# Peeling the first trip out of the stream and tile loops in the cached-attention, RWKV and output phases

A Trainium2 kernel in raw Bass, reviewed for correctness before it was run.

## The reference

~~~python
import jax, jax.numpy as jnp
from jax import lax
import numpy as np
D_MODEL = 1024
BATCH = 1
SEQ = 2048
DEPTH = 1
DEC_BATCH = 8
DEC_SEQ = 16
PAST_LEN = 256
CHUNK = 64
LEFT_CHUNKS = 8
LEFT_CONTEXT = LEFT_CHUNKS * CHUNK
MIX_WIDTH = D_MODEL
HEAD_DIM = 64
ATT_WIDTH = MIX_WIDTH // 2
RWKV_WIDTH = MIX_WIDTH - ATT_WIDTH
ATT_HEADS = ATT_WIDTH // HEAD_DIM
RWKV_HEADS = RWKV_WIDTH // HEAD_DIM
MAX_REL_DIST = 128
DECAY_LORA = 64
ICLR_LORA = 64
RMS_EPS = 1e-6
GN_EPS = 64e-5
ATT_COLS = 4 * ATT_WIDTH
RWKV_SHIFT_COLS = 3 * RWKV_WIDTH + DECAY_LORA + ICLR_LORA
IN_COLS = ATT_COLS + RWKV_SHIFT_COLS + RWKV_WIDTH
kernel_name = 'hymba_chunkattn_rwkv7_stream_step'
F32 = jnp.float32
def rms_norm(x, g):
    xf = x.astype(F32)
    y = xf * lax.rsqrt(jnp.mean(xf * xf, axis=-1, keepdims=True) + RMS_EPS)
    return (y * g.astype(F32)).astype(x.dtype)
def rel_bias(table, q_pos, k_pos):
    rel = jnp.clip(q_pos[:, None] - k_pos[None, :], -MAX_REL_DIST, MAX_REL_DIST) + MAX_REL_DIST
    return table.astype(F32)[:, rel]
def split_projection(proj):
    att = proj[..., :ATT_COLS]
    rcols = proj[..., ATT_COLS:ATT_COLS + RWKV_SHIFT_COLS]
    g_r = proj[..., ATT_COLS + RWKV_SHIFT_COLS:]
    return att, rcols, g_r
def attn_qkv(att, q_gain, k_gain):
    B, T, _ = att.shape
    q, k, v, g = jnp.split(att, 4, axis=-1)
    q = rms_norm(q.reshape(B, T, ATT_HEADS, HEAD_DIM), q_gain)
    k = rms_norm(k.reshape(B, T, ATT_HEADS, HEAD_DIM), k_gain)
    v = v.reshape(B, T, ATT_HEADS, HEAD_DIM)
    return q, k, v, g
def chunk_band_attention(q, k, v, table):
    B, T, H, Dh = q.shape
    nc = T // CHUNK
    pad = ((0, 0), (LEFT_CONTEXT, 0), (0, 0), (0, 0))
    kp = jnp.pad(k, pad).reshape(B, nc + LEFT_CHUNKS, CHUNK, H, Dh)
    vp = jnp.pad(v, pad).reshape(B, nc + LEFT_CHUNKS, CHUNK, H, Dh)
    kb = jnp.concatenate([kp[:, j:j + nc] for j in range(LEFT_CHUNKS + 1)], axis=2)
    vb = jnp.concatenate([vp[:, j:j + nc] for j in range(LEFT_CHUNKS + 1)], axis=2)
    qc = q.reshape(B, nc, CHUNK, H, Dh)
    s = jnp.einsum('bnqhd,bnkhd->bnhqk', qc.astype(F32), kb.astype(F32)) * (Dh ** -0.5)
    q_off = jnp.arange(CHUNK, dtype=jnp.int32)
    k_off = jnp.arange((LEFT_CHUNKS + 1) * CHUNK, dtype=jnp.int32) - LEFT_CONTEXT
    s = s + rel_bias(table, q_off, k_off)[None, None]
    valid = (jnp.arange(nc, dtype=jnp.int32)[:, None] * CHUNK + k_off[None, :]) >= 0
    s = jnp.where(valid[None, :, None, None, :], s, jnp.finfo(F32).min)
    p = jax.nn.softmax(s, axis=-1)
    o = jnp.einsum('bnhqk,bnkhd->bnqhd', p, vb.astype(F32))
    return o.reshape(B, T, H * Dh)
def cached_band_attention(q, k_new, v_new, cache_k, cache_v, table):
    B, Tn, H, Dh = q.shape
    W = cache_k.shape[2]
    kc = jnp.concatenate([cache_k.astype(F32), k_new.transpose(0, 2, 1, 3).astype(F32)], axis=2)
    vc = jnp.concatenate([cache_v.astype(F32), v_new.transpose(0, 2, 1, 3).astype(F32)], axis=2)
    s = jnp.einsum('bqhd,bhkd->bhqk', q.astype(F32), kc) * (Dh ** -0.5)
    q_off = jnp.arange(Tn, dtype=jnp.int32)
    k_off = jnp.arange(W + Tn, dtype=jnp.int32) - W
    s = s + rel_bias(table, q_off, k_off)[None]
    p = jax.nn.softmax(s, axis=-1)
    o = jnp.einsum('bhqk,bhkd->bqhd', p, vc)
    return o.reshape(B, Tn, H * Dh)
def wkv_scan(r, decay, k, v, kk, a, state0):
    def step(S, inp):
        r_t, w_t, k_t, v_t, kk_t, a_t = inp
        sa = jnp.einsum('bhij,bhj->bhi', S, -kk_t)
        S = (S * w_t[:, :, None, :] + sa[..., None] * (kk_t * a_t)[:, :, None, :]
             + v_t[..., None] * k_t[:, :, None, :])
        y = jnp.einsum('bhij,bhj->bhi', S, r_t)
        return S, y
    xs = tuple(jnp.moveaxis(t, 1, 0) for t in (r, decay, k, v, kk, a))
    S, ys = lax.scan(step, state0.astype(F32), xs)
    return jnp.moveaxis(ys, 0, 1), S
def rwkv_branch(cur, prev, state0, g, mix, w0, w_up, a0, a_up, k_k, k_a, r_k, gn_g, gn_b):
    B, T, _ = cur.shape
    xs = cur + (prev - cur) * mix
    r, k, v, wd, ad = jnp.split(xs, [RWKV_WIDTH, 2 * RWKV_WIDTH, 3 * RWKV_WIDTH,
                                     3 * RWKV_WIDTH + DECAY_LORA], axis=-1)
    w = -jax.nn.softplus(-(w0 + jnp.tanh(wd) @ w_up).astype(F32)) - 0.5
    decay = jnp.exp(-jnp.exp(w))
    a = jax.nn.sigmoid((a0 + ad @ a_up).astype(F32))
    heads = lambda t: t.astype(F32).reshape(B, T, RWKV_HEADS, HEAD_DIM)
    kk = heads(k * k_k)
    kk = kk * lax.rsqrt(jnp.maximum(jnp.sum(kk * kk, axis=-1, keepdims=True), 1e-24))
    k = k.astype(F32) * (1.0 + (a - 1.0) * k_a.astype(F32))
    r, k, v, a, decay = heads(r), heads(k), heads(v), heads(a), heads(decay)
    y, S = wkv_scan(r, decay, k, v, kk, a, state0)
    mu = jnp.mean(y, axis=-1, keepdims=True)
    var = jnp.mean(jnp.square(y - mu), axis=-1, keepdims=True)
    y = ((y - mu) * lax.rsqrt(var + GN_EPS)).reshape(B, T, RWKV_WIDTH) * gn_g.astype(F32) + gn_b.astype(F32)
    y = y + (jnp.sum(r * k * r_k.astype(F32), axis=-1, keepdims=True) * v).reshape(B, T, RWKV_WIDTH)
    return y * jax.nn.silu(g.astype(F32)), S
def merge_out(o_a, g_a, o_r, w_out, dtype):
    z = jnp.concatenate([o_a * jax.nn.silu(g_a.astype(F32)), o_r], axis=-1)
    return (z.astype(dtype) @ w_out).astype(dtype)
def setup_inputs(seed: int = 0) -> dict:
    key = jax.random.key(seed)
    ks = jax.random.split(key, 24)
    n = lambda i, shape: jax.random.normal(ks[i], shape, F32)
    win = min(LEFT_CONTEXT, PAST_LEN)
    return {
        'x_prompt': n(0, (BATCH, SEQ, D_MODEL)),
        'x_sample': n(1, (DEC_BATCH, DEC_SEQ, D_MODEL)),
        'cache_attn_k': n(2, (DEPTH, DEC_BATCH, ATT_HEADS, win, HEAD_DIM)),
        'cache_attn_v': n(3, (DEPTH, DEC_BATCH, ATT_HEADS, win, HEAD_DIM)),
        'state_rwkv_wkv': 0.1 * n(4, (DEPTH, DEC_BATCH, RWKV_HEADS, HEAD_DIM, HEAD_DIM)),
        'state_rwkv_shift': n(5, (DEPTH, DEC_BATCH, 1, RWKV_SHIFT_COLS)),
        'norm_gain': 1.0 + 0.05 * n(6, (DEPTH, D_MODEL)),
        'w_in': n(7, (DEPTH, D_MODEL, IN_COLS)) * D_MODEL ** -0.5,
        'q_norm_gain': 1.0 + 0.05 * n(8, (DEPTH, HEAD_DIM)),
        'k_norm_gain': 1.0 + 0.05 * n(9, (DEPTH, HEAD_DIM)),
        'rel_pos_bias': 0.1 * n(10, (DEPTH, ATT_HEADS, 2 * MAX_REL_DIST + 1)),
        'shift_mix': jax.random.uniform(ks[11], (DEPTH, RWKV_SHIFT_COLS), F32),
        'decay_base': jax.random.uniform(ks[12], (DEPTH, RWKV_WIDTH), F32, -6.0, -1.0),
        'decay_lora_up': 0.1 * n(13, (DEPTH, DECAY_LORA, RWKV_WIDTH)),
        'iclr_base': 0.1 * n(14, (DEPTH, RWKV_WIDTH)),
        'iclr_lora_up': n(15, (DEPTH, ICLR_LORA, RWKV_WIDTH)) * ICLR_LORA ** -0.5,
        'key_remove_scale': 0.85 + 0.05 * n(16, (DEPTH, RWKV_WIDTH)),
        'key_iclr_scale': 1.0 + 0.05 * n(17, (DEPTH, RWKV_WIDTH)),
        'bonus_scale': 0.1 * n(18, (DEPTH, RWKV_HEADS, HEAD_DIM)),
        'out_norm_gain': 1.0 + 0.05 * n(19, (DEPTH, RWKV_WIDTH)),
        'out_norm_bias': 0.01 * n(20, (DEPTH, RWKV_WIDTH)),
        'w_out': n(21, (DEPTH, MIX_WIDTH, D_MODEL)) * MIX_WIDTH ** -0.5,
    }
def reference(x_prompt, x_sample, cache_attn_k, cache_attn_v, state_rwkv_wkv, state_rwkv_shift,
              norm_gain, w_in, q_norm_gain, k_norm_gain, rel_pos_bias, shift_mix,
              decay_base, decay_lora_up, iclr_base, iclr_lora_up, key_remove_scale,
              key_iclr_scale, bonus_scale, out_norm_gain, out_norm_bias, w_out):
    h_p, h_s = x_prompt, x_sample
    kp_l, vp_l, ks_l, vs_l, sp_l, ss_l, shp_l, shs_l = [], [], [], [], [], [], [], []
    for l in range(DEPTH):
        rw = (shift_mix[l], decay_base[l], decay_lora_up[l], iclr_base[l], iclr_lora_up[l],
              key_remove_scale[l], key_iclr_scale[l], bonus_scale[l], out_norm_gain[l], out_norm_bias[l])
        B, T, _ = h_p.shape
        proj = rms_norm(h_p, norm_gain[l]) @ w_in[l]
        att, rcols, g_r = split_projection(proj)
        q, k, v, g_a = attn_qkv(att, q_norm_gain[l], k_norm_gain[l])
        o_a = chunk_band_attention(q, k, v, rel_pos_bias[l])
        prev = jnp.concatenate([jnp.zeros_like(rcols[:, :1]), rcols[:, :-1]], axis=1)
        o_r, S_p = rwkv_branch(rcols, prev, jnp.zeros((B, RWKV_HEADS, HEAD_DIM, HEAD_DIM), F32), g_r, *rw)
        h_p = h_p + merge_out(o_a, g_a, o_r, w_out[l], h_p.dtype)
        win = min(LEFT_CONTEXT, T)
        kp_l.append(k[:, T - win:].transpose(0, 2, 1, 3))
        vp_l.append(v[:, T - win:].transpose(0, 2, 1, 3))
        sp_l.append(S_p)
        shp_l.append(rcols[:, -1:])
        proj = rms_norm(h_s, norm_gain[l]) @ w_in[l]
        att, rcols, g_r = split_projection(proj)
        q, k, v, g_a = attn_qkv(att, q_norm_gain[l], k_norm_gain[l])
        o_a = cached_band_attention(q, k, v, cache_attn_k[l], cache_attn_v[l], rel_pos_bias[l])
        prev = jnp.concatenate([state_rwkv_shift[l].astype(rcols.dtype), rcols[:, :-1]], axis=1)
        o_r, S_s = rwkv_branch(rcols, prev, state_rwkv_wkv[l], g_r, *rw)
        h_s = h_s + merge_out(o_a, g_a, o_r, w_out[l], h_s.dtype)
        ks_l.append(k.transpose(0, 2, 1, 3))
        vs_l.append(v.transpose(0, 2, 1, 3))
        ss_l.append(S_s)
        shs_l.append(rcols[:, -1:])
    return (h_p, h_s, jnp.stack(kp_l), jnp.stack(vp_l), jnp.stack(ks_l), jnp.stack(vs_l),
            jnp.stack(sp_l), jnp.stack(ss_l), jnp.stack(shp_l), jnp.stack(shs_l))
_drawn_inputs = setup_inputs
def setup_inputs(seed=0):
    import zlib
    import numpy as np
    out = dict(_drawn_inputs(seed))
    spreads = {}
    factors = {'q_norm_gain': 8.0, 'rel_pos_bias': 8.0, 'out_norm_gain': 3.085, 'out_norm_bias': 23.124}
    for name, (base, spread) in spreads.items():
        noise = np.random.default_rng([zlib.crc32(name.encode()), seed]).standard_normal(out[name].shape)
        drawn = base * np.exp(spread * noise) if base else spread * noise
        out[name] = __import__('jax').numpy.asarray(drawn.astype(out[name].dtype))
    for name, factor in factors.items():
        out[name] = (out[name] * factor).astype(out[name].dtype)
    return out
~~~

## The kernel before

This version passed the check below.

Parts that the change does not touch are left out, as marked.

~~~python
from contextlib import ExitStack
import concourse.bass as bass
from concourse import mybir
F32 = mybir.dt.float32
F32R = mybir.dt.float32r
ACT = mybir.ActivationFunctionType
ALU = mybir.AluOpType
AX_X = mybir.AxisListType.X
P = 128
D = 1024
KT = D // P
HD = 64
H = 8
PAIRS = H // 2
AW = H * HD
TILES = 16
DEC = TILES
NS, SL = 8, 16
PAST = 256
SLOTS = 5
WIN = SLOTS * P
NEAR = 2 * P
FAR = WIN - NEAR
MAXREL = 128
CH = 64
MASKED = -3.0e38
SCALE = HD ** -0.5
EPS = 1e-6
SHIFT_COLS = 3 * AW + 128
ACT_TABLES = "natural_log_exp_and_others"
def wait(eng, sem, value):
    if isinstance(value, int) and value <= 0:
        return
    eng.wait_ge(sem, value)
def t_known(t):
    return isinstance(t, int)
def rows_of(dram, width):
    return dram.rearrange("b s d -> (b s) d")
def prompt_steps(eng, step):
    for t in range(4):
        step(t, t % 2)
    with eng.Fori(4, 12, 2) as t:
        step(t, 0)
        step(t + 1, 1)
    for t in range(12, TILES):
        step(t, t % 2)
def clear_semaphores(nc, held):
    with nc.Block() as block:
        @block.gpsimd
        def _(pool):
            for sem in held:
                pool.sem_clear(sem)
def attention_phase(nc, io):
    with ExitStack() as ctx:
        def sb(name, shape, dt=F32):
            return ctx.enter_context(nc.sbuf_tensor(name, shape, dt))
        held = []
        def sem(name):
            held.append(ctx.enter_context(nc.semaphore(name)))
            return held[-1]
        QKV = 3 * AW
# ... lines 62 to 88 left out
        ps_proj = [ctx.enter_context(nc.psum_tensor(f"a_ps_proj{i}", [P, 512], F32)) for i in range(2)]
        ps_score = [ctx.enter_context(nc.psum_tensor(f"a_ps_score{i}", [P, 1024], F32)) for i in range(2)]
        ps_turn = ctx.enter_context(nc.psum_tensor("a_ps_turn", [P, 512], F32))
        ps_out = ctx.enter_context(nc.psum_tensor("a_ps_out", [P, 512], F32))
# ... lines 93 to 106 left out
        qk_turned, qkT_ready, shifted = sem("a_qk_turned"), sem("a_qkT_ready"), sem("a_shifted")
        score_ready, biased, max_ready = sem("a_score_ready"), sem("a_biased"), sem("a_max_ready")
        p_ready, p_turned, pT_ready, pv_done = sem("a_p_ready"), sem("a_p_turned"), sem("a_pT_ready"), sem("a_pv_done")
        inv_ready, out_ready, out_stored = sem("a_inv_ready"), sem("a_out_ready"), sem("a_out_stored")
        kv_stored = sem("a_kv_stored")
# ... lines 112 to 117 left out
        WB = QKV // P
        PAR = [0]
# ... lines 120 to 128 left out
        def _(sp):
# ... lines 130 to 183 left out
            sp.wait_ge(kv_stored, 16 * (2 * 4 + 2 * NS + 3))
            sp.wait_ge(xT_stored, 16 * (TILES + 1))
            sp.wait_ge(out_stored, 16 * TILES)
        @block.gpsimd
        def _(pool):
# ... lines 189 to 206 left out
            def step(t, u):
                if not t_known(t) or t < TILES - 1:
                    split_lo(t + 2, u)
                apply_gain(t + 1)
            prompt_steps(pool, step)
        @block.scalar
        def _(act):
# ... lines 214 to 235 left out
            def read_v(n, u):
                act.wait_ge(proj_ready, 3 * n + 3)
                wait(act, pv_done, H * (n - 1))
                wait(act, shifted, 2 * (n - 1))
                nc.scalar.activation(v[u][:, SLOTS - 1, :], ps_proj[u][:], ACT.Copy).then_inc(proj_read, 1)
# ... lines 241 to 251 left out
            def read_qT(n):
                act.wait_ge(qk_turned, 2 * n + 1)
                wait(act, score_ready, H * n)
                nc.scalar.activation(qT[:], ps_turn[:].rearrange("p (g n) -> p g n", g=PAIRS), ACT.Copy).then_inc(qkT_ready, 1)
            def read_kT(n, u):
# ... lines 257 to 266 left out
            def read_pT(t, h, lo):
                act.wait_ge(p_turned, H * t + h + 1)
                wait(act, pv_done, H * t + h - 1)
                nc.scalar.activation(pT[h % 2][:, lo * P:WIN], ps_score[h % 2][:, lo * P:WIN], ACT.Copy).then_inc(pT_ready, 1)
            norm_stats(0, 0)
            split_hi(0, 0)
# ... lines 273 to 285 left out
            def step(t, u):
                PAR[0] = 1 - u
                lo = first_slot(t)
                more = not t_known(t) or t < TILES - 1
                for h in range(H):
                    if h >= 1:
# ... lines 292 to 310 left out
        def _(dve):
# ... lines 312 to 328 left out
            def bias_and_max(t, h, lo):
                dve.wait_ge(score_ready, H * t + h + 1)
                wait(dve, p_turned, H * t + h - 1)
                s, out = ps_score[h % 2], probs[h % 2]
                if lo * P < FAR:
# ... lines 334 to 336 left out
                nc.vector.scalar_tensor_tensor(out=out[:, near:WIN], in0=s[:, near:WIN], scalar=SCALE,
                                               in1=near_bias[:, h, near - FAR:NEAR], op0=ALU.mult,
                                               op1=ALU.add).then_inc(biased, 1)
                dve.wait_ge(biased, H * t + h + 1)
                nc.vector.tensor_reduce(neg_max[h % 2], out[:, lo * P:WIN], AX_X, ALU.max,
                                        negate=True).then_inc(max_ready, 1)
            def shift_window(n, u):
                lo = first_slot(n)
                dve.wait_ge(qkT_ready, 2 * n)
                wait(dve, score_ready, H * (n - 1))
                wait(dve, shifted, 2 * (n - 1))
                nc.vector.tensor_copy(kT[u][:, :, lo * P:FAR + P], kT[1 - u][:, :, (lo + 1) * P:WIN]).then_inc(shifted, 1)
                dve.wait_ge(proj_read, 3 * n)
                wait(dve, pv_done, H * (n - 1))
                nc.vector.tensor_copy(v[u][:, lo:SLOTS - 1, :], v[1 - u][:, lo + 1:SLOTS, :]).then_inc(shifted, 1)
            nc.vector.memset(eps, EPS).then_inc(eps_ready, 1)
# ... lines 353 to 379 left out
            def step(t, u):
                lo = first_slot(t)
                more = not t_known(t) or t < TILES - 1
                for h in range(H):
                    bias_and_max(t, h, lo)
# ... lines 385 to 396 left out
                dve.wait_ge(inv_ready, t + 1)
                dve.wait_ge(pv_done, H * (t + 1))
                wait(dve, out_stored, 16 * t)
                inv = row_inv.rearrange("p (h o) -> p h o", o=1).broadcast_to([P, H, HD])
# ... lines 401 to 404 left out
        def _(pe):
# ... lines 406 to 439 left out
            def scores(t, u, h, lo):
                c, o = h // 2, HD * (h % 2)
                if h == 0:
                    pe.wait_ge(qkT_ready, 2 * t + 2)
                    wait(pe, shifted, 2 * t - 1)
                wait(pe, pT_ready, H * t + h - 1)
                for a, b in ((lo * P, 512), (512, WIN)):
                    if a < b:
                        mm = nc.tensor.matmul(ps_score[h % 2][:, a:b], qT[o:o + HD, c, :], kT[u][o:o + HD, c, a:b],
                                              start=True, stop=True)
                mm.then_inc(score_ready, 1)
            def turn_probs(t, h, lo):
                pe.wait_ge(p_ready, H * t + h + 1)
                for s in range(lo, SLOTS):
                    last = nc.tensor.transpose(ps_score[h % 2][:, s * P:(s + 1) * P], probs[h % 2][:, s * P:(s + 1) * P],
                                               ident[:])
                last.then_inc(p_turned, 1)
            def weigh_values(t, u, h, lo):
                pe.wait_ge(pT_ready, H * t + h + 1)
                if h == 0:
                    wait(pe, out_ready, t)
                    wait(pe, shifted, 2 * t)
                    pe.wait_ge(proj_read, 3 * (t + 1))
                for s in range(lo, SLOTS):
                    mm = nc.tensor.matmul(ps_out[:, h * HD:(h + 1) * HD], pT[h % 2][:, s * P:(s + 1) * P],
                                          v[u][:, s, h * HD:(h + 1) * HD], start=(s == lo), stop=(s == SLOTS - 1))
                mm.then_inc(pv_done, 1)
            pe.wait_ge(ident_ready, 1)
            for n in (0, 1):
# ... lines 469 to 474 left out
            def step(t, u):
                lo = first_slot(t)
                more = not t_known(t) or t < TILES - 1
                ahead = projection(t + 1, 1 - u)
                def fill(n):
# ... lines 480 to 497 left out
def cached_attention_phase(nc, io):
    with ExitStack() as ctx:
        def sb(name, shape, dt=F32):
            return ctx.enter_context(nc.sbuf_tensor(name, shape, dt))
        held = []
        def sem(name):
            held.append(ctx.enter_context(nc.semaphore(name)))
            return held[-1]
        DK = PAST // P
        DW = PAST + P
        BW = DW + P - SL
        G2 = 2 * SL
        k_c = [sb(f"c_k{i}", [P, DK, AW]) for i in range(2)]
        v_c = [sb(f"c_v{i}", [P, DK, AW]) for i in range(2)]
        kcT = [sb(f"c_kT{i}", [P, DK, PAIRS, P]) for i in range(2)]
        q_blocks = [sb(f"c_q{i}", [P, PAIRS, 2, SL]) for i in range(2)]
        qT, knT, v_n = sb("c_qT", [P, PAIRS, P]), sb("c_knT", [P, PAIRS, P]), sb("c_vn", [P, AW])
        bias = sb("c_bias", [P, BW])
        probs = [sb(f"c_probs{i}", [P, DW]) for i in range(2)]
        pT = [sb(f"c_pT{i}", [P, DK + 1, P]) for i in range(2)]
        oT, o_tok = sb("c_oT", [P, PAIRS, P]), sb("c_o", [P, AW])
        ident = sb("c_ident", [P, P])
        small = sb("c_small", [P, 8])
        ps_k = ctx.enter_context(nc.psum_tensor("c_ps_k", [P, DK * AW], F32))
        ps_s = [ctx.enter_context(nc.psum_tensor(f"c_ps_s{i}", [P, 512], F32)) for i in range(2)]
        ps_p = [ctx.enter_context(nc.psum_tensor(f"c_ps_p{i}", [P, 512], F32)) for i in range(2)]
        ps_o = [ctx.enter_context(nc.psum_tensor(f"c_ps_o{i}", [P, 512], F32)) for i in range(2)]
        new_loaded, bias_loaded = sem("c_new_loaded"), sem("c_bias_loaded")
        kv_loaded = [sem(f"c_kv_loaded{i}") for i in range(2)]
        ident_zero, ident_ready, bias_masked, q_zero = sem("c_ident_zero"), sem("c_ident_ready"), sem("c_bias_masked"), sem("c_q_zero")
        q_ready, k_turned, kcT_ready = sem("c_q_ready"), sem("c_k_turned"), sem("c_kcT_ready")
        score_ready, biased, max_ready, p_exp = sem("c_score_ready"), sem("c_biased"), sem("c_max_ready"), sem("c_p_exp")
        inv_ready, p_ready, p_turned, pT_ready = sem("c_inv_ready"), sem("c_p_ready"), sem("c_p_turned"), sem("c_pT_ready")
        pv_done, oT_ready, o_turned, o_ready, o_stored = sem("c_pv_done"), sem("c_oT_ready"), sem("c_o_turned"), sem("c_o_ready"), sem("c_o_stored")
        ctx.callback(clear_semaphores, nc, held)
        block = ctx.enter_context(nc.Block())
        def streams(eng, first, second):
            with eng.Fori(0, NS // 2) as i:
                for half in (first, second):
                    half(i * 2, 0)
                    half(i * 2 + 1, 1)
        @block.sync
        def _(sp):
            sp.dma_start(qT[:], io["qT_new"]).then_inc(new_loaded, 16)
            sp.dma_start(knT[:], io["kT_new"]).then_inc(new_loaded, 16)
            sp.dma_start(v_n[:], io["v_new"]).then_inc(new_loaded, 16)
            rev = io["rev_table"].tensor
            sp.wait_ge(bias_masked, 1)
            for h in range(H):
                rows = slice(h * SL, (h + 1) * SL)
                sp.dma_start(bias[rows, 0:P], bass.AP(rev, h * P * 3 * P, [[0, SL], [1, P]])).then_inc(bias_loaded, 16)
                sp.dma_start(bias[rows, P:PAST], bass.AP(rev, h * P * 3 * P + P - 1, [[3 * P - 1, SL], [1, P]])).then_inc(bias_loaded, 16)
                sp.dma_start(bias[rows, DW - SL:DW], bass.AP(rev, h * P * 3 * P + PAST - 1, [[3 * P - 1, SL], [1, SL]])).then_inc(bias_loaded, 16)
            def load(b, u):
                sp.wait_ge(pv_done, b - u)
                for s in range(DK):
                    for buf, cache in ((k_c, "cache_attn_k"), (v_c, "cache_attn_v")):
                        src = io[cache][0, bass.ds(b, 1), :, s * P:(s + 1) * P, :].rearrange("o h s d -> s (o h) d")
                        sp.dma_start(buf[u][:, s, :].rearrange("p (h d) -> p h d", h=H), src).then_inc(kv_loaded[u], 16)
            streams(sp, load, lambda b, u: None)
            sp.wait_ge(o_ready, 1)
            sp.dma_start(io["o_att"][DEC * P:(DEC + 1) * P, :], o_tok[:]).then_inc(o_stored, 16)
            sp.wait_ge(o_stored, 16)
        @block.gpsimd
        def _(pool):
            nc.gpsimd.memset(bias[:], MASKED).then_inc(bias_masked, 1)
            nc.gpsimd.memset(q_blocks[0][:], 0.0).then_inc(q_zero, 1)
            nc.gpsimd.memset(q_blocks[1][:], 0.0).then_inc(q_zero, 1)
            nc.gpsimd.memset(ident[:], 0.0).then_inc(ident_zero, 1)
            pool.wait_ge(ident_zero, 1)
            nc.gpsimd.affine_select(out=ident[:], in_=ident[:], compare_op=ALU.not_equal, fill=1.0, base=0,
                                    pattern=[[-1, P]], channel_multiplier=1).then_inc(ident_ready, 1)
        @block.scalar
        def _(act):
            act.preload_act_table_set(ACT_TABLES)
            def keys_and_exp(b, u):
                act.wait_ge(k_turned, b + 1)
                act.wait_ge(score_ready, b - u)
                nc.scalar.activation(kcT[u][:], ps_k[:].rearrange("p (s c n) -> p s c n", s=DK, c=PAIRS),
                                     ACT.Copy).then_inc(kcT_ready, 1)
                act.wait_ge(max_ready, b + 1)
                nc.scalar.activation(probs[u][:], probs[u][:], ACT.Exp, bias=small[:, u:u + 1],
                                     accum_out=small[:, 2 + u:3 + u]).then_inc(p_exp, 1)
            def read_pT(b, u):
                act.wait_ge(p_turned, b + 1)
                act.wait_ge(pv_done, b - u)
                nc.scalar.activation(pT[u][:], ps_p[u][:, 0:DW].rearrange("p (s n) -> p s n", n=P),
                                     ACT.Copy).then_inc(pT_ready, 1)
            streams(act, keys_and_exp, read_pT)
            act.wait_ge(o_turned, 1)
            nc.scalar.activation(o_tok[:], ps_p[0][:], ACT.Copy).then_inc(o_ready, 1)
        @block.vector
        def _(dve):
            dve.wait_ge(new_loaded, 48)
            dve.wait_ge(q_zero, 2)
            dve.wait_ge(bias_loaded, 16 * 3 * H)
            def queries_and_max(b, u):
                dve.wait_ge(score_ready, b - u)
                for i in range(2):
                    nc.vector.tensor_copy(q_blocks[u][i * HD:(i + 1) * HD, :, i, :],
                                          qT[i * HD:(i + 1) * HD, :, bass.ds(b * SL, SL)]).then_inc(q_ready, 1)
                dve.wait_ge(score_ready, b + 1)
                dve.wait_ge(p_turned, b - u)
                nc.vector.scalar_tensor_tensor(out=probs[u][:, 0:PAST], in0=ps_s[u][:, 0:PAST], scalar=SCALE,
                                               in1=bias[:, 0:PAST], op0=ALU.mult, op1=ALU.add)
                nc.vector.scalar_tensor_tensor(out=probs[u][:, PAST:DW], in0=ps_s[u][:, PAST:DW], scalar=SCALE,
                                               in1=bias[:, bass.ds(DW - SL - b * SL, P)], op0=ALU.mult,
                                               op1=ALU.add).then_inc(biased, 1)
                dve.wait_ge(biased, b + 1)
                nc.vector.tensor_reduce(small[:, u:u + 1], probs[u][:], AX_X, ALU.max, negate=True).then_inc(max_ready, 1)
            def normalise_and_keep(b, u):
                dve.wait_ge(p_exp, b + 1)
                nc.vector.reciprocal(small[:, 4 + u:5 + u], small[:, 2 + u:3 + u]).then_inc(inv_ready, 1)
                dve.wait_ge(inv_ready, b + 1)
                nc.vector.tensor_scalar(probs[u][:], probs[u][:], small[:, 4 + u:5 + u], None, ALU.mult).then_inc(p_ready, 1)
                dve.wait_ge(pv_done, b + 1)
                for i in range(2):
                    half = slice(i * HD, (i + 1) * HD)
                    src = ps_o[u][half, 0:P].rearrange("p (c i q) -> p c i q", c=PAIRS, i=2)[:, :, i, :]
                    nc.vector.tensor_copy(oT[half, :, bass.ds(b * SL, SL)], src).then_inc(oT_ready, 1)
            streams(dve, queries_and_max, normalise_and_keep)
        @block.tensor
        def _(pe):
            pe.wait_ge(ident_ready, 1)
            pe.wait_ge(new_loaded, 48)
            def turn_and_score(b, u):
                pe.wait_ge(kv_loaded[u], 32 * b + (64 - 32 * u))
                pe.wait_ge(kcT_ready, b)
                for s in range(DK):
                    for c in range(PAIRS):
                        last = nc.tensor.transpose(ps_k[:, (s * PAIRS + c) * P:(s * PAIRS + c + 1) * P],
                                                   k_c[u][:, s, c * P:(c + 1) * P], ident[:])
                last.then_inc(k_turned, 1)
                pe.wait_ge(q_ready, 2 * b + 2)
                pe.wait_ge(biased, b - u)
                pe.wait_ge(kcT_ready, b + 1)
                for c in range(PAIRS):
                    lhs = q_blocks[u][:, c, :, :].rearrange("p i q -> p (i q)")
                    nc.tensor.matmul(ps_s[u][c * G2:(c + 1) * G2, 0:PAST], lhs, kcT[u][:, :, c, :], start=True, stop=True)
                    last = nc.tensor.matmul(ps_s[u][c * G2:(c + 1) * G2, PAST:DW], lhs, knT[:, c, :], start=True, stop=True)
                last.then_inc(score_ready, 1)
            def turn_and_weigh(b, u):
                pe.wait_ge(pT_ready, b - u)
                pe.wait_ge(p_ready, b + 1)
                for s in range(DK + 1):
                    last = nc.tensor.transpose(ps_p[u][:, s * P:(s + 1) * P], probs[u][:, s * P:(s + 1) * P], ident[:])
                last.then_inc(p_turned, 1)
                pe.wait_ge(oT_ready, 2 * (b - u))
                pe.wait_ge(pT_ready, b + 1)
                for c in range(PAIRS):
                    cols = slice(c * P, (c + 1) * P)
                    for s in range(DK + 1):
                        vs = v_c[u][:, s, cols] if s < DK else v_n[:, cols]
                        last = nc.tensor.matmul(ps_o[u][:, c * G2:(c + 1) * G2], vs, pT[u][:, s, c * G2:(c + 1) * G2],
                                                start=(s == 0), stop=(s == DK))
                last.then_inc(pv_done, 1)
            streams(pe, turn_and_score, turn_and_weigh)
            pe.wait_ge(oT_ready, 2 * NS)
            pe.wait_ge(pT_ready, NS)
            for c in range(PAIRS):
                last = nc.tensor.transpose(ps_p[0][:, c * P:(c + 1) * P], oT[:, c, :], ident[:])
            last.then_inc(o_turned, 1)
def shape_constants():
    import numpy as np
    p = np.arange(P)[:, None]
    c = np.arange(P)[None, :]
    c64 = np.arange(CH)[None, :]
    out = {"ident": p == c, "ident_c": p % CH == c64, "head_ones": p // HD == c // HD, "head_of": p // HD == np.arange(2)[None, :],
           "stream_of": p // SL == np.arange(NS)[None, :]}
    for mode, size in (("p", CH), ("s", SL)):
        same = p // size == c // size
        out[f"lower_{mode}"] = same & (p > c)
        out[f"upper_{mode}"] = np.concatenate([same & (p < c), same & (p <= c)], 1)
        levels = []
        w = 2
        while w <= size:
            i = p % CH
            levels.append((i // w == c64 // w) & (i % w < w // 2) & (c64 % w >= w // 2))
# ... lines 676 to 679 left out
CONST_AT, CONST_W = {}, 0
# ... lines 681 to 683 left out
SHIFT_TILES = SHIFT_COLS // P
GT = 4
def rwkv_projection_phase(nc, io):
    with ExitStack() as ctx:
        def sb(name, shape, dt=F32):
            return ctx.enter_context(nc.sbuf_tensor("j_" + name, shape, dt))
        held = []
        def sem(name):
            held.append(ctx.enter_context(nc.semaphore("j_" + name)))
# ... lines 693 to 698 left out
        ps = [ctx.enter_context(nc.psum_tensor(f"j_ps{i}", [P, GT * P], F32)) for i in range(2)]
# ... lines 700 to 705 left out
        GROUPS = TILES // GT
        OF = (SHIFT_TILES - SHIFT_TILES // 2, SHIFT_TILES // 2)
        ctx.callback(clear_semaphores, nc, held)
        block = ctx.enter_context(nc.Block())
        def groups(eng, step):
            step(0, GT)
            with eng.Fori(1, GROUPS) as g:
                step(g, GT)
            step(GROUPS, 1)
# ... lines 715 to 718 left out
        def _(sp):
# ... lines 720 to 737 left out
            step(0, GT)
            with sp.Fori(1, GROUPS - 1) as g:
                step(g, GT)
            step(GROUPS - 1, GT)
# ... lines 742 to 745 left out
        def _(act):
# ... lines 747 to 754 left out
            for b in range(1, SHIFT_TILES):
                act.wait_ge(w_loaded[b % 2], 16 * (b // 2 + 1))
                nc.scalar.activation(w_hi[:, :, b * P:(b + 1) * P], w_raw[b % 2][:], ACT.Copy).then_inc(w_hi_ready, 1)
            with act.Fori(1, GROUPS) as g:
                split(g, GT)
            split(GROUPS, 1)
# ... lines 761 to 782 left out
        def _(pe):
# ... lines 784 to 796 left out
            groups(pe, step)
def merged(first, second):
    runs = [first, second]
    at = [next(r, None) for r in runs]
    while at != [None, None]:
        i = 1 if at[0] is None or (at[1] is not None and at[1] < at[0]) else 0
        at[i] = next(runs[i], None)
def rwkv_phase(nc, io):
    with ExitStack() as ctx:
        def sb(name, shape, dt=F32):
            return ctx.enter_context(nc.sbuf_tensor("r_" + name, shape, dt))
        held = []
        def sem(name):
            held.append(ctx.enter_context(nc.semaphore("r_" + name)))
# ... lines 811 to 815 left out
        CT = SHIFT_TILES
        PW = PAIRS * P
        KAPPA = 0.6065306597126334
        GN_EPS = 64e-5
        LN_UP = 65536.0
        NCH = P // CH
# ... lines 822 to 854 left out
        def bank(name):
            return ctx.enter_context(nc.psum_tensor("r_ps_" + name, [P, 512], F32))
# ... lines 857 to 866 left out
        DECAY, ICLR, REMOVE, KICLR, BONUS, KICLR_REST = range(6)
# ... lines 868 to 895 left out
        JOBS = ["decay", "iclr", "kk_sum", "v_tok", "k_tok", "b_tok", "A0", "A1", "AK00", "AK10", "AK01", "AK11",
                "RB0", "RB1", "bonus"]
        JOBS_OF = (len(JOBS) - len(JOBS) // 2, len(JOBS) // 2)
        LEVELS = {"p": 6, "s": 4}
        LP = LEVELS["p"]
        def job_count(t, name):
            j = JOBS.index(name)
            return j % 2, JOBS_OF[j % 2] * t + j // 2
        def free_bank(t, name):
            b, n = job_count(t, name)
            wait(nc.tensor, job_read[b], n)
            return ps_job[b], job_written[b]
        def written(eng, t, name):
            b, n = job_count(t, name)
            eng.wait_ge(job_written[b], n + 1)
            return ps_job[b], job_read[b]
        def was_written(eng, t, name):
            b, n = job_count(t, name)
            wait(eng, job_written[b], n + 1 - JOBS_OF[b])
        def was_read(eng, t, name):
            b, n = job_count(t, name)
            eng.wait_ge(job_read[b], n + 1)
        def need(eng, t, *names):
            for n in names:
                eng.wait_ge(ready[n], t + 1)
        def past(eng, t, *names):
            for n in names:
                wait(eng, ready[n], t)
        def tiles(eng, front, back):
            def both(t, u, mode_next="p"):
                merged(front(t + 1, 1 - u, mode_next) if mode_next else iter(()), back(t, u, "p" if mode_next else "s"))
            for _ in front(0, 0, "p"):
                pass
            with eng.Fori(0, (TILES - 2) // 2) as i:
                both(i * 2, 0)
                both(i * 2 + 1, 1)
            both(TILES - 2, 0)
            both(TILES - 1, 1, "s")
            both(DEC, 0, None)
        def runs(ap, mode):
            n, size = (NCH, CH) if mode == "p" else (NS, SL)
            return ap[:, :, 0:n * (size + 1)].rearrange("p c (n l) -> p c n l", n=n)
        def by_run(ap, mode):
            return ap.rearrange("p c (n l) -> p c n l", n=NCH if mode == "p" else NS)
        def cur_views(u, mode):
            if mode == "p":
                return cur[u][:, :, 1:P + 1], cur[u][:, :, 0:P]
            v = runs(cur[u], mode)
            return v[:, :, :, 1:], v[:, :, :, 0:SL]
        ctx.callback(clear_semaphores, nc, held)
        block = ctx.enter_context(nc.Block())
        @block.sync
        def _(sp):
            def load_cur(t, u):
                sp.dma_start(cur[u][:, :, 0:P + 1], io["proj_T"][:, :, bass.ds(t * P, P + 1)].rearrange("c p n -> p c n")).then_inc(cur_loaded[u], 16)
            sp.dma_start(cur[0][:, :, 1:P + 1], io["proj_T"][:, :, 1:P + 1].rearrange("c p n -> p c n")).then_inc(cur_loaded[0], 16)
            sp.dma_start(consts[:], io["shape_consts"]).then_inc(params_loaded, 16)
            def column(dst, src):
                sp.dma_start(dst, src.rearrange("(c p) -> p c", p=P), allow_slow_non_contiguous=True).then_inc(params_loaded, 16)
            column(per_ch[:, 0:CT], io["shift_mix"][0])
            column(chan(DECAY), io["decay_base"][0])
            column(chan(ICLR), io["iclr_base"][0])
            column(chan(REMOVE), io["key_remove_scale"][0])
            column(chan(KICLR), io["key_iclr_scale"][0])
# ... lines 960 to 968 left out
            def load_front(t, u, mode):
                yield 8
                if t_known(t) and t >= TILES - 1:
                    return
                need(sp, t, "xs")
# ... lines 974 to 981 left out
            for _ in load_front(0, 0, "p"):
                pass
            with sp.Fori(0, (TILES - 2) // 2 - 1) as i:
                merged(load_front(i * 2 + 1, 1, "p"), store_back(i * 2, 0, "p"))
                merged(load_front(i * 2 + 2, 0, "p"), store_back(i * 2 + 1, 1, "p"))
            for t in range(TILES - 4, TILES):
                merged(load_front(t + 1, 1 - t % 2, "p"), store_back(t, t % 2, "p"))
            sp.dma_start(io["shift_prompt_new"].rearrange("a b c (k p) -> p (a b c k)", p=P), cur[1][:, :, P],
# ... lines 990 to 1002 left out
            sp.wait_ge(stored, 16 * (NS + 4))
            sp.wait_ge(o_stored, 16 * (TILES + 1))
        @block.gpsimd
        def _(pool):
# ... lines 1007 to 1313 left out
        def _(pe):
# ... lines 1315 to 1376 left out
            def back(t, u, mode):
# ... lines 1378 to 1445 left out
                else:
                    yield 22
                    pe.wait_ge(state_ready, NCH * TILES)
                    for c in range(PAIRS):
                        last = nc.tensor.transpose(ps_s[:, pair_cols(c)], state[:, c, :], ident)
# ... lines 1451 to 1488 left out
def output_phase(nc, io):
    with ExitStack() as ctx:
        def sb(name, shape, dt=F32):
            return ctx.enter_context(nc.sbuf_tensor(name, shape, dt))
        def sem(name):
            return ctx.enter_context(nc.semaphore(name))
        w_hi, w_lo = sb("o_w_hi", [P, KT, 2 * D], F32R), sb("o_w_lo", [P, KT, 2 * D], F32R)
        w_raw = [sb(f"o_w_raw{i}", [P, KT, P]) for i in range(2)]
        xT = [sb(f"o_xT{i}", [P, KT, P]) for i in range(2)]
        x_hi, x_lo = sb("o_x_hi", [P, KT, P], F32R), sb("o_x_lo", [P, KT, P], F32R)
        o_tok = [sb(f"o_o{i}", [P, 2, AW]) for i in range(2)]
        gate, z = sb("o_gate", [P, 2, AW]), sb("o_z", [P, 2, AW])
        z_hi, z_lo = sb("o_z_hi", [P, KT, P], F32R), sb("o_z_lo", [P, KT, P], F32R)
        x_tok = [sb(f"o_x{i}", [P, D]) for i in range(2)]
        y_tok = sb("o_y", [P, D])
        ident = sb("o_ident", [P, P])
        ps_gate = [ctx.enter_context(nc.psum_tensor(f"o_ps_gate{i}", [P, D], F32)) for i in range(2)]
        ps_zT = ctx.enter_context(nc.psum_tensor("o_ps_zT", [P, D], F32))
        ps_y = ctx.enter_context(nc.psum_tensor("o_ps_y", [P, D], F32))
        ident_zero, ident_ready = sem("o_ident_zero"), sem("o_ident_ready")
        w_loaded = [sem(f"o_w_loaded{i}") for i in range(2)]
        w_hi_ready, w_lo_ready = sem("o_w_hi_ready"), sem("o_w_lo_ready")
        xT_loaded = [sem(f"o_xT_loaded{i}") for i in range(2)]
        o_loaded = [sem(f"o_o_loaded{i}") for i in range(2)]
        x_loaded = [sem(f"o_x_loaded{i}") for i in range(2)]
        x_hi_ready, x_lo_ready, gate_ready = sem("o_x_hi_ready"), sem("o_x_lo_ready"), sem("o_gate_ready")
        gate_silu, z_ready = sem("o_gate_silu"), sem("o_z_ready")
        z_turned, z_hi_ready, z_lo_ready = sem("o_z_turned"), sem("o_z_hi_ready"), sem("o_z_lo_ready")
        y_summed, y_ready, y_stored = sem("o_y_summed"), sem("o_y_ready"), sem("o_y_stored")
        N = TILES + 1
        w_in = io["w_in"][0].rearrange("(k p) n -> p k n", p=P)
        w_out = io["w_out"][0].rearrange("(k p) n -> p k n", p=P)
        GATE_ATT, GATE_RWKV = 3 * AW, 4 * AW + SHIFT_COLS
        blocks = ([w_in[:, :, GATE_ATT + i * P:GATE_ATT + (i + 1) * P] for i in range(4)]
                  + [w_in[:, :, GATE_RWKV + i * P:GATE_RWKV + (i + 1) * P] for i in range(4)]
                  + [w_out[:, :, i * P:(i + 1) * P] for i in range(8)])
        block = ctx.enter_context(nc.Block())
        def tiles(eng, step):
            with eng.Fori(0, TILES // 2) as i:
                step(i * 2, 0)
                step(i * 2 + 1, 1)
            step(DEC, 0)
        def loads(t, u):
            return 8 * t + 16 - 8 * u
        @block.sync
        def _(sp):
            for b, w in enumerate(blocks[:2]):
                sp.dma_start(w_raw[b % 2][:], w).then_inc(w_loaded[b % 2], 16)
            for u in range(2):
                sp.dma_start(xT[u][:], io["xT"][u]).then_inc(xT_loaded[u], 16)
            for b, w in enumerate(blocks):
                if b >= 2:
                    sp.wait_ge(w_lo_ready, b - 1)
                    sp.dma_start(w_raw[b % 2][:], w).then_inc(w_loaded[b % 2], 16)
            for u in range(2):
                sp.dma_start(o_tok[u][:, 0, :], io["o_att"][u * P:(u + 1) * P, :]).then_inc(o_loaded[u], 16)
                sp.dma_start(o_tok[u][:, 1, :], io["o_rwkv"][u * P:(u + 1) * P, :]).then_inc(o_loaded[u], 16)
                sp.dma_start(x_tok[u][:], rows_of(io["x_prompt"], D)[u * P:(u + 1) * P, :]).then_inc(x_loaded[u], 16)
            def store(t):
                last = t_known(t) and t == DEC
                y = rows_of(io["y_sample"], D) if last else rows_of(io["y_prompt"], D)[bass.ds(t * P, P), :]
                sp.wait_ge(y_ready, 2 * t + 2)
                sp.dma_start(y, y_tok[:]).then_inc(y_stored, 16)
            def move(t, u, nxt):
                sp.wait_ge(x_lo_ready, t + 1)
                sp.dma_start(xT[u][:], io["xT"][bass.ds(nxt, 1)].rearrange("a p k n -> (a p) k n")).then_inc(xT_loaded[u], 16)
                sp.wait_ge(z_ready, t + 1)
                sp.dma_start(o_tok[u][:, 0, :], io["o_att"][bass.ds(nxt * P, P), :]).then_inc(o_loaded[u], 16)
                sp.dma_start(o_tok[u][:, 1, :], io["o_rwkv"][bass.ds(nxt * P, P), :]).then_inc(o_loaded[u], 16)
# ... lines 1558 to 1560 left out
                sp.dma_start(x_tok[u][:], x).then_inc(x_loaded[u], 16)
            with sp.Fori(0, TILES // 2 - 1) as i:
                move(i * 2, 0, i * 2 + 2)
                move(i * 2 + 1, 1, i * 2 + 3)
            move(TILES - 2, 0, DEC)
            store(TILES - 1)
            store(DEC)
            sp.wait_ge(y_stored, 16 * N)
# ... lines 1569 to 1658 left out
_INS = ["x_prompt", "x_sample", "cache_attn_k", "cache_attn_v", "state_rwkv_wkv", "state_rwkv_shift", "norm_gain",
        "w_in", "q_norm_gain", "k_norm_gain", "rel_pos_bias", "shift_mix", "decay_base", "decay_lora_up", "iclr_base",
        "iclr_lora_up", "key_remove_scale", "key_iclr_scale", "bonus_scale", "out_norm_gain", "out_norm_bias", "w_out"]
_OUTS = [("y_prompt", (1, TILES * P, D)), ("y_sample", (NS, SL, D)),
# ... lines 1663 to 1666 left out
_SCRATCH = [("xT", (TILES + 1, P, KT, P)), ("o_att", ((TILES + 1) * P, AW)), ("o_rwkv", ((TILES + 1) * P, AW)),
            ("proj_T", (SHIFT_TILES, P, 1 + (TILES + 1) * P)), ("rev_table", (H, P, 3 * P)), ("qT_new", (P, PAIRS, P)), ("kT_new", (P, PAIRS, P)), ("v_new", (P, AW))]
def program(nc, io):
    attention_phase(nc, io)
# ... lines 1671 to 1674 left out
def kernel(**inputs):
    import numpy as _np
    import concourse.bacc as _bacc
    from concourse.bass_utils import run_bass_kernel_spmd as _run
    nc = _bacc.Bacc("TRN2", target_bir_lowering=False, num_devices=1)
    arrays, io = {}, {}
    for name in _INS:
        a = _np.ascontiguousarray(inputs[name])
        arrays[f"in_{name}"] = a
        io[name] = nc.dram_tensor(f"in_{name}", a.shape, F32, kind="ExternalInput").ap()
    arrays["shape_consts"] = _np.ascontiguousarray(_np.concatenate(list(shape_constants().values()), 1))
    io["shape_consts"] = nc.dram_tensor("shape_consts", (P, CONST_W), F32, kind="ExternalInput").ap()
    for name, shape in _OUTS:
        io[name] = nc.dram_tensor(f"out_{name}", shape, F32, kind="ExternalOutput").ap()
    for name, shape in _SCRATCH:
        io[name] = nc.dram_tensor(f"scratch_{name}", shape, F32, kind="Internal").ap()
# ... lines 1691 to 1694 left out
~~~

## The change

The first loop trip of each of the three phases is written out with constant indices, and the runtime loop starts at trip 1. In the first trip the waits that guard buffer reuse and whose value comes out at 0 or less have nothing to wait for. With constant indices the `wait` helper drops them when the program is built. The order of streams and tiles on every engine stays as it was.

~~~diff
--- before.py
+++ after.py
@@ -531,9 +531,12 @@
         pv_done, oT_ready, o_turned, o_ready, o_stored = sem("c_pv_done"), sem("c_oT_ready"), sem("c_o_turned"), sem("c_o_ready"), sem("c_o_stored")
         ctx.callback(clear_semaphores, nc, held)
         block = ctx.enter_context(nc.Block())
         def streams(eng, first, second):
-            with eng.Fori(0, NS // 2) as i:
+            for half in (first, second):
+                half(0, 0)
+                half(1, 1)
+            with eng.Fori(1, NS // 2) as i:
                 for half in (first, second):
                     half(i * 2, 0)
                     half(i * 2 + 1, 1)
         @block.sync
@@ -548,9 +551,9 @@
                 sp.dma_start(bias[rows, 0:P], bass.AP(rev, h * P * 3 * P, [[0, SL], [1, P]])).then_inc(bias_loaded, 16)
                 sp.dma_start(bias[rows, P:PAST], bass.AP(rev, h * P * 3 * P + P - 1, [[3 * P - 1, SL], [1, P]])).then_inc(bias_loaded, 16)
                 sp.dma_start(bias[rows, DW - SL:DW], bass.AP(rev, h * P * 3 * P + PAST - 1, [[3 * P - 1, SL], [1, SL]])).then_inc(bias_loaded, 16)
             def load(b, u):
-                sp.wait_ge(pv_done, b - u)
+                wait(sp, pv_done, b - u)
                 for s in range(DK):
                     for buf, cache in ((k_c, "cache_attn_k"), (v_c, "cache_attn_v")):
                         src = io[cache][0, bass.ds(b, 1), :, s * P:(s + 1) * P, :].rearrange("o h s d -> s (o h) d")
                         sp.dma_start(buf[u][:, s, :].rearrange("p (h d) -> p h d", h=H), src).then_inc(kv_loaded[u], 16)
@@ -571,17 +574,17 @@
         def _(act):
             act.preload_act_table_set(ACT_TABLES)
             def keys_and_exp(b, u):
                 act.wait_ge(k_turned, b + 1)
-                act.wait_ge(score_ready, b - u)
+                wait(act, score_ready, b - u)
                 nc.scalar.activation(kcT[u][:], ps_k[:].rearrange("p (s c n) -> p s c n", s=DK, c=PAIRS),
                                      ACT.Copy).then_inc(kcT_ready, 1)
                 act.wait_ge(max_ready, b + 1)
                 nc.scalar.activation(probs[u][:], probs[u][:], ACT.Exp, bias=small[:, u:u + 1],
                                      accum_out=small[:, 2 + u:3 + u]).then_inc(p_exp, 1)
             def read_pT(b, u):
                 act.wait_ge(p_turned, b + 1)
-                act.wait_ge(pv_done, b - u)
+                wait(act, pv_done, b - u)
                 nc.scalar.activation(pT[u][:], ps_p[u][:, 0:DW].rearrange("p (s n) -> p s n", n=P),
                                      ACT.Copy).then_inc(pT_ready, 1)
             streams(act, keys_and_exp, read_pT)
             act.wait_ge(o_turned, 1)
@@ -591,14 +594,14 @@
             dve.wait_ge(new_loaded, 48)
             dve.wait_ge(q_zero, 2)
             dve.wait_ge(bias_loaded, 16 * 3 * H)
             def queries_and_max(b, u):
-                dve.wait_ge(score_ready, b - u)
+                wait(dve, score_ready, b - u)
                 for i in range(2):
                     nc.vector.tensor_copy(q_blocks[u][i * HD:(i + 1) * HD, :, i, :],
                                           qT[i * HD:(i + 1) * HD, :, bass.ds(b * SL, SL)]).then_inc(q_ready, 1)
                 dve.wait_ge(score_ready, b + 1)
-                dve.wait_ge(p_turned, b - u)
+                wait(dve, p_turned, b - u)
                 nc.vector.scalar_tensor_tensor(out=probs[u][:, 0:PAST], in0=ps_s[u][:, 0:PAST], scalar=SCALE,
                                                in1=bias[:, 0:PAST], op0=ALU.mult, op1=ALU.add)
                 nc.vector.scalar_tensor_tensor(out=probs[u][:, PAST:DW], in0=ps_s[u][:, PAST:DW], scalar=SCALE,
                                                in1=bias[:, bass.ds(DW - SL - b * SL, P)], op0=ALU.mult,
@@ -621,29 +624,29 @@
             pe.wait_ge(ident_ready, 1)
             pe.wait_ge(new_loaded, 48)
             def turn_and_score(b, u):
                 pe.wait_ge(kv_loaded[u], 32 * b + (64 - 32 * u))
-                pe.wait_ge(kcT_ready, b)
+                wait(pe, kcT_ready, b)
                 for s in range(DK):
                     for c in range(PAIRS):
                         last = nc.tensor.transpose(ps_k[:, (s * PAIRS + c) * P:(s * PAIRS + c + 1) * P],
                                                    k_c[u][:, s, c * P:(c + 1) * P], ident[:])
                 last.then_inc(k_turned, 1)
                 pe.wait_ge(q_ready, 2 * b + 2)
-                pe.wait_ge(biased, b - u)
+                wait(pe, biased, b - u)
                 pe.wait_ge(kcT_ready, b + 1)
                 for c in range(PAIRS):
                     lhs = q_blocks[u][:, c, :, :].rearrange("p i q -> p (i q)")
                     nc.tensor.matmul(ps_s[u][c * G2:(c + 1) * G2, 0:PAST], lhs, kcT[u][:, :, c, :], start=True, stop=True)
                     last = nc.tensor.matmul(ps_s[u][c * G2:(c + 1) * G2, PAST:DW], lhs, knT[:, c, :], start=True, stop=True)
                 last.then_inc(score_ready, 1)
             def turn_and_weigh(b, u):
-                pe.wait_ge(pT_ready, b - u)
+                wait(pe, pT_ready, b - u)
                 pe.wait_ge(p_ready, b + 1)
                 for s in range(DK + 1):
                     last = nc.tensor.transpose(ps_p[u][:, s * P:(s + 1) * P], probs[u][:, s * P:(s + 1) * P], ident[:])
                 last.then_inc(p_turned, 1)
-                pe.wait_ge(oT_ready, 2 * (b - u))
+                wait(pe, oT_ready, 2 * (b - u))
                 pe.wait_ge(pT_ready, b + 1)
                 for c in range(PAIRS):
                     cols = slice(c * P, (c + 1) * P)
                     for s in range(DK + 1):
@@ -925,9 +928,11 @@
             def both(t, u, mode_next="p"):
                 merged(front(t + 1, 1 - u, mode_next) if mode_next else iter(()), back(t, u, "p" if mode_next else "s"))
             for _ in front(0, 0, "p"):
                 pass
-            with eng.Fori(0, (TILES - 2) // 2) as i:
+            both(0, 0)
+            both(1, 1)
+            with eng.Fori(1, (TILES - 2) // 2) as i:
                 both(i * 2, 0)
                 both(i * 2 + 1, 1)
             both(TILES - 2, 0)
             both(TILES - 1, 1, "s")
@@ -1523,9 +1528,11 @@
                   + [w_in[:, :, GATE_RWKV + i * P:GATE_RWKV + (i + 1) * P] for i in range(4)]
                   + [w_out[:, :, i * P:(i + 1) * P] for i in range(8)])
         block = ctx.enter_context(nc.Block())
         def tiles(eng, step):
-            with eng.Fori(0, TILES // 2) as i:
+            step(0, 0)
+            step(1, 1)
+            with eng.Fori(1, TILES // 2) as i:
                 step(i * 2, 0)
                 step(i * 2 + 1, 1)
             step(DEC, 0)
         def loads(t, u):
~~~

## The check

The check is the build for the chip, then a run in the instruction-level simulator with its race detector on. The run must end, and the outputs must be finite and agree with the reference within bounds. The ways it can end:

A. it passes
B. a data race: two accesses to the same memory (SBUF, PSUM or DRAM) that nothing orders, a PSUM bank conflict among them
C. a semaphore race: a wait that different increments can meet, or an increment or clear that is not ordered with a wait and can change what the wait sees
D. deadlock or hang: instructions wait on each other for ever, whether the build finds the cycle, the simulator stops, or the run times out
E. NaN or inf turns up in an output or on the way
F. wrong values: finite, but they differ from the reference by more than the check allows
G. a read of memory that was never written or still holds another tile's data, or an access out of bounds
H. the build refuses the kernel: no space, an operand or instruction that the hardware rules do not allow, or a check of the builder such as low-precision accumulation
I. the chip stops the program with an error

## The review, before the run

**Trip coverage.** `streams` emits `half(0, 0)`, `half(1, 1)` for each half, then `Fori(1, NS // 2)`, which runs i = 1..3 and b = 2..7. That is eight streams, as before, with both firsts ahead of both seconds.
- RWKV `tiles` emits `front(0)`, `both(0, 0)`, `both(1, 1)`, i = 1..6 for tiles 2..13, then 14, 15 and DEC.
- Output `tiles` emits 0, 1, i = 1..7 for 2..15, then DEC.
- Every engine calling a helper gets the same peel. The sync queues in RWKV and output keep their own loops, whose counts depend only on t.

**Cached attention, dropped waits.** `wait` skips only an `int` value `<= 0`. The changed sites have value `b - u`, `2 * (b - u)` or `b`. For b = 0, u = 0 and b = 1, u = 1 the first two are 0, and the old runtime wait on 0 ordered nothing. `wait(pe, kcT_ready, b)` is 0 for b = 0 but 1 for b = 1, so it stays where it is needed: `ps_k` is shared by both streams.

**Cached attention, buffers.**
- `k_c[u]`, `v_c[u]`: streams 0 and 1 are first uses. Streams 2 and 3 both wait for `pv_done >= 2`. PE waits `32 * b + (64 - 32 * u)`, which is 64, 64, 128, 128 against four DMAs of 16 per load. Safe.
- `kcT[u]`: the first write has no earlier reader. Streams 2 and 3 wait `score_ready >= 2`.
- `q_blocks[u]`: the zero fill is ordered by `dve.wait_ge(q_zero, 2)`, and PE waits `q_ready >= 2 * b + 2`.
- `ps_s[u]`, `ps_p[u]`, `ps_o[u]` have separate banks per parity. Their guards `biased`, `pT_ready` and `oT_ready` become real at b = 2 with values 2, 2 and 4.
- `probs[u]`: DVE write, ACT exponent, DVE scale and PE transpose are chained by `max_ready`, `p_exp`, `p_ready` and `p_turned`; all of these waits are `b + 1` or are live from b = 2.

**Static indices.** The bias window starts at 368 for b = 0 and 352 for b = 1. With width 128 the larger end is 496, exactly `BW`. `bass.ds` with a constant was already used by `store(TILES - 1)`. Slicing the cache with `bass.ds(b, 1)` leaves a unit dimension, so `(o h)` still merges.

**RWKV.** `free_bank`, `past` and `was_written` all go through `wait`. For `was_written` at t = 0 the value is `j // 2 + 1 - JOBS_OF`, at most 0, and is skipped. At t = 1 it is `j // 2 + 1`, which is live. `front` was already built with a constant 0, so its code handles that. `back` now sees constant 0 and 1 for the first time.

**Output.** `loads(t, u)` gives 16 for tiles 0 and 1, matching the first DMA into each buffer.

**Numerics and initialisation.** No operand, accumulation flag, dtype or first write changes.

**Least trusted place.** The omitted bodies of RWKV `back` and the output `step` now get constant t = 0 and 1. A branch on `t_known(t)` alone that assumes the tail would pick the wrong path. A plain `wait_ge` with literal 0 might be unwelcome to the builder. The visible branches test the value too, as in `t_known(t) and t >= TILES - 1`. The edit converts the cached waits that can be zero and leaves the other phases' step code alone, which suggests those already use `wait`.

Removing zero waits takes away no happens-before edge, and no increment is added or lost. A new race, deadlock or wrong value would have to come from the omitted code.

A 80%, B 4%, C 3%, D 3%, E 1%, F 3%, G 1%, H 4%, I 1%.

Forecast: A

## The result

The version passed the check.

## Which parts matter

Each of these was run through the same check:

- the change without its part at lines 575 to 583 (from `act.wait_ge(score_ready, b - u)`) of the kernel before: passed the check
- the change without its part at lines 595 to 600 (from `dve.wait_ge(score_ready, b - u)`) of the kernel before: passed the check
- the change without its part at lines 625 to 632 (from `pe.wait_ge(kcT_ready, b)`) of the kernel before: passed the check

## Why

In the lines shown, the change keeps each order of work and drops only waits that were already met. `wait` returns early only for an `int` that is `<= 0`, so a loop register always gives a real wait. In the peeled trips the converted values of the form `b - u` are 0 for stream 0 with u = 0 and stream 1 with u = 1. A wait for 0 orders nothing, so nothing is lost.

**Trip counts.** `streams` gives 2 + 3 × 2 = 8 streams. RWKV `tiles` gives 2 + 6 × 2 + 3 = 17 backs. Output `tiles` gives 2 + 7 × 2 + 1 = 17 steps. Every engine that calls a helper gets the same peel, and RWKV and output sync keep unchanged loops that still cover their tiles. Had a `Fori` kept its start at 0 beside the peel, the first pair would run twice. Its waits of the form `b + 1` would already be met, so they would no longer order the second run (not run).

**`k_c`, `v_c`.** The sync queue refills them, and `wait(sp, pv_done, b - u)` is what holds it back. It is dropped for streams 0 and 1, the first uses, and stands at 2 for streams 2 and 3. PE wants `32 * b + (64 - 32 * u)`, that is 64 for each of the first two streams and 128 for the next two, against 4 × 16 per load. Without the wait in the loop, a load could overwrite keys or values still being read (not run).

**`ps_k`.** One buffer serves both parities. `wait(pe, kcT_ready, b)` is 1 for stream 1, so it stays. Even so, PE is already ordered. In the stream before it has passed `pe.wait_ge(kcT_ready, b + 1)`, which is the same value, and only then comes to the next transposes.

**Banks with a parity.** `ps_s`, `ps_p` and `ps_o` get their first write in the peel, so there is no earlier reader. For streams 2 and 3, `biased` and `pT_ready` are awaited at 2 and `oT_ready` at 4, and the values grow with each later pair.

**Constant indices.** The bias window starts at `DW - SL - b * SL`. That is 368 for b = 0, ending at 496, which is `BW`; for b = 1 it ends at 480.

**RWKV jobs.** `JOBS_OF` is (8, 7). For t = 0 `was_written` asks for at most 0, and for t = 1 for `j // 2 + 1`, which is live.

**The conversions themselves.** Three runs left out the converted waits on the scalar queue, on the vector queue and on the first part of the tensor queue. All three passed. So the build and the simulator take `wait_ge` with a literal 0 there, and those six conversions are not what makes the version pass. They only leave out idle instructions.

**Not settled.** No run left out the conversion in `load` or the two in `turn_and_weigh`, and none undid a peel. The bodies of RWKV `back` and the output `step` with constant t = 0 and 1 are mostly left out above. That they hold rests on the passing run alone. Whether the peel saves time is not run.

## On a chip

The pass says nothing of the time saved, nor does it show that no two engines meet in one PSUM bank on silicon, where the Trainium skill's page "PSUM — Partial Sum Buffer" says a collision ends in status 1004. The code adds no new exposure of that kind in the cached phase, since the dropped waits had value 0 and the order of work is unchanged; no chip run is shown.

## The review in hindsight

The forecast was right. The step that decided it was to work out `b - u` for the two peeled streams, find 0 both times, and note that a wait for 0 orders nothing; the trip counts then showed that each stream and tile is still run once.

One remark was wrong in detail. The review says that `wait(pe, kcT_ready, b)` "stays where it is needed" because `ps_k` is shared. The sharing is real, but `pe.wait_ge(kcT_ready, b + 1)` in `turn_and_score` of the stream before already makes PE wait for the same count, so the wait is redundant there. Reading one stream further back in PE's own order would have shown it.

The review also left weight on a `wait_ge` with literal 0 being "unwelcome to the builder". The three runs with plain waits put back show that it is accepted on the scalar, vector and tensor queues. That doubt was fair beforehand, and it was kept small.

The doubt about `back` and the output `step` under constant indices could not be closed from the lines shown, and the review said so.

## What to carry to other kernels

When a loop's first trips are peeled, count the trips on every engine that shares the helper, then put the constant indices into each wait. A `wait_ge` whose value comes out at 0 orders nothing, so dropping it takes away no ordering; one that comes out above 0 is to be kept unless the order it gives is already there, for instance because the same engine has already waited for at least that count on the same semaphore, with no clear in between. For each guard that remains, look at what the same engine has already waited for, because an earlier wait may make it redundant. The runs here show that in this kernel six conversions, two on each of three queues, can be undone one queue at a time without changing the verdict.
